# A change to a kernel

A Trainium2 kernel in raw Bass. Each change is traced through the code before it is run; then its result is given, and at the end why.

## The inputs

From the reference program:

~~~python
D_MODEL = 1024
BATCH = 1
SEQ = 512
DEPTH = 2
CHUNK = 64
SUB = 8
EPS = 1e-6
D_FF = 4 * D_MODEL
HALF_MIX = D_MODEL // 2
HG_DK = 128
HG_HEADS = HALF_MIX // 128
HG_DV = HALF_MIX // HG_HEADS
HG_KD = HG_HEADS * HG_DK
HG_VD = HG_HEADS * HG_DV
GLA_HEADS = HALF_MIX // 128
GLA_DV = HALF_MIX // GLA_HEADS
GLA_DK = GLA_DV // 2
GLA_KD = GLA_HEADS * GLA_DK
GLA_VD = GLA_HEADS * GLA_DV
GLA_GATE_RANK = 16
GLA_GATE_TEMP = 16.0
EVEN_SPLITS = (HG_KD, HG_KD, HG_VD, HG_VD, GLA_KD, GLA_KD, GLA_VD, GLA_VD, GLA_GATE_RANK)
EVEN_IN = 2 * HG_KD + 2 * HG_VD + 2 * GLA_KD + 2 * GLA_VD + GLA_GATE_RANK
EVEN_MIX = HG_VD + GLA_VD
MLA_HEADS = D_MODEL // 128
MLA_Q_RANK = 3 * D_MODEL // 8
MLA_KV_RANK = D_MODEL // 4
MLA_NOPE = 128
MLA_ROPE = 64
MLA_V = 128
ODD_SPLITS = (MLA_Q_RANK, MLA_KV_RANK, MLA_ROPE)
ODD_IN = MLA_Q_RANK + MLA_KV_RANK + MLA_ROPE
ROPE_THETA = 10000.0
Q_BLOCK = 128
MAX_POS_OFFSET = 8192
N_EVEN = (DEPTH + 1) // 2
N_ODD = DEPTH // 2
def setup_inputs(seed: int = 0) -> dict:
    key = jax.random.key(seed)
    ks = jax.random.split(key, 18)
    f32 = jnp.float32
    def dense(k, shape):
        return jax.random.normal(k, shape, f32) * shape[-2] ** -0.5
    def gain(k, shape):
        return 1.0 + 0.02 * jax.random.normal(k, shape, f32)
    x = jax.random.normal(ks[0], (BATCH, SEQ, D_MODEL), f32)
    offset = jax.random.randint(ks[1], (BATCH, 1), 0, MAX_POS_OFFSET, dtype=jnp.int32)
    positions = offset + jnp.arange(SEQ, dtype=jnp.int32)[None, :]
    return {
        'x': x,
        'positions': positions,
        'norm_gains': gain(ks[2], (DEPTH, 4, D_MODEL)),
        'ev_w_in': dense(ks[3], (N_EVEN, D_MODEL, EVEN_IN)),
        'hg_lb_table': 0.5 * jax.random.normal(ks[4], (N_EVEN + 1, HG_KD), f32),
        'gla_w_gate': dense(ks[5], (N_EVEN, GLA_GATE_RANK, GLA_KD)),
        'gla_b_gate': 0.1 * jax.random.normal(ks[6], (N_EVEN, GLA_KD), f32),
        'hg_out_norm': gain(ks[7], (N_EVEN, HG_DV)),
        'gla_out_norm': gain(ks[8], (N_EVEN, GLA_DV)),
        'ev_w_out': dense(ks[9], (N_EVEN, EVEN_MIX, D_MODEL)),
        'od_w_in': dense(ks[10], (N_ODD, D_MODEL, ODD_IN)),
        'mla_q_norm': gain(ks[11], (N_ODD, MLA_Q_RANK)),
        'mla_w_uq': dense(ks[12], (N_ODD, MLA_Q_RANK, MLA_HEADS * (MLA_NOPE + MLA_ROPE))),
        'mla_kv_norm': gain(ks[13], (N_ODD, MLA_KV_RANK)),
        'mla_w_ukv': dense(ks[14], (N_ODD, MLA_KV_RANK, MLA_HEADS * (MLA_NOPE + MLA_V))),
        'od_w_out': dense(ks[15], (N_ODD, MLA_HEADS * MLA_V, D_MODEL)),
        'mlp_w1': dense(ks[16], (DEPTH, D_MODEL, D_FF)),
        'mlp_w2': dense(ks[17], (DEPTH, D_FF, D_MODEL)),
    }
def setup_inputs(seed=0):
    import zlib
    import numpy as np
    out = dict(_drawn_inputs(seed))
    spreads = {}
    factors = {'hg_out_norm': 5.228, 'gla_out_norm': 5.345, 'mla_q_norm': 8.0, 'mla_kv_norm': 4.675}
    for name, (base, spread) in spreads.items():
        noise = np.random.default_rng([zlib.crc32(name.encode()), seed]).standard_normal(out[name].shape)
        drawn = base * np.exp(spread * noise) if base else spread * noise
        out[name] = __import__('jax').numpy.asarray(drawn.astype(out[name].dtype))
    for name, factor in factors.items():
        out[name] = (out[name] * factor).astype(out[name].dtype)
    return out
~~~

## The kernel

This version passes the check below. Parts that the changes do not touch are left out, as marked.

~~~python
from contextlib import ExitStack
import concourse.bass as bass
from concourse import mybir
ALU = mybir.AluOpType
ACT = mybir.ActivationFunctionType
F32 = mybir.dt.float32
F32R = mybir.dt.float32r
I32 = mybir.dt.int32
AX_X = mybir.AxisListType.X
P = 128
T = 512
D = 1024
KD = D // P
NT = T // P
F = 4 * D
GROUPS = F // D
EPS = 1e-6
EXP_MAX = -87.0
HEADS = 4
GLA_DK = 64
GATE_RANK = 16
GATE_TEMP = 16.0
LEVELS = 7
PAIRS = 7
Q_RANK_T, KV_RANK_T = 3, 2
MLA_HEADS = 8
NOPE, ROPE, VDIM = 128, 64, 128
SCALE = float(NOPE + ROPE) ** -0.5
MASKED = -1e30
HQ, HF, HI, HG, GQ, GK, GV, GR, GA = 0, 512, 1024, 1536, 2048, 2304, 2560, 3072, 3584
V_LB, V_BG, V_HGN, V_GLN, V_QN, V_KVN, V_ROWS = 64, 72, 74, 75, 76, 79, 81
STAGE, SPLIT = 2, 4
UNIT = KD * P
TWO_PI_A, TWO_PI_B, TWO_PI_C = 6.28125, 0.0019350051879882812, 3.0199159819567e-07
MAGIC = 12582912.0
PI_IN = 3.1415925
def trunk(nc, x, positions, norm_gains, ev_w_in, hg_lb_table, gla_w_gate, gla_b_gate, hg_out_norm,
          gla_out_norm, ev_w_out, od_w_in, mla_q_norm, mla_w_uq, mla_kv_norm, mla_w_ukv, od_w_out,
          mlp_w1, mlp_w2, rope_const, out):
    PACKS = [("gla", 0), ("gla", 1), ("hg", 0), ("hg", 1), ("hg", 2), ("hg", 3)]
    HEAD = [4, 5, 6, 7, 0, 1, 2, 3]
    PACK_OF = [0, 0, 1, 1, 2, 3, 4, 5]
    FIRST = [0, 2, 4, 5, 6, 7]
    def gate_col(o):
        return GR + (HEAD[o] - 4) * P if HEAD[o] >= 4 else HG + HEAD[o] * P
    def key_tiles(p):
        kind, a = PACKS[p]
        if kind == "gla":
            return [(("k", p), GK + a * P), (("q", p), GQ + a * P), (("z", p), None)]
        return [(("f", p), HF + a * P), (("q", p), HQ + a * P)]
    def value_tiles(p):
        kind, a = PACKS[p]
        return [(("v", o), (GV + (HEAD[o] - 4) * P) if kind == "gla" else HI + a * P)
                for o in range(8) if PACK_OF[o] == p]
    GATES = [(), (), (0, 1), (2, 3), (), (4,), (5,), (6, 7)]
    SLOTS = []
    late = []
    for st in range(8):
        values = value_tiles(st - 1) if 1 <= st < 7 else []
        turned = [(("w", o), None) for (_, o), _ in values]
        keys = key_tiles(st) if st < 6 else []
        gates = [(("g", o), gate_col(o)) for o in GATES[st]]
        first = (keys or gates)[:1]
        todo = values + first + turned + [t for t in gates + keys if t not in first]
        items = [(st - 1, lv) for lv in range(LEVELS + 2)] if 1 <= st < 7 else []
        groups = [(o, c) for o in range(8) if PACK_OF[o] == st - 2 for c in range(NT)] if st >= 2 else []
        if st == 7:
            todo += [(None, None)] * 2
        long_ = [i for i, (tile, col) in enumerate(todo) if col is not None or tile is None]
        n = len(long_)
        shares = [late] + [groups[a * len(groups) // n:(a + 1) * len(groups) // n] for a in range(n)]
        late = shares.pop()
        for i, (tile, col) in enumerate(todo):
            a = long_.index(i) if i in long_ else None
            its = [] if not a else items[(a - 1) * len(items) // (n - 1):a * len(items) // (n - 1)]
            SLOTS.append((tile, col, its, [] if a is None else shares[a],
                          st if i == len(todo) - 1 and st < 6 else None))
    SLOTS += [(None, None, [], late, None)] + [(None, None, [], [], None)] * 5
    OUTPUTS, SQUARES, SUMS, MIXES = [[[] for _ in SLOTS] for _ in range(4)]
    pending = [[], []]
    for i, (tile, col, _, groups, _) in enumerate(SLOTS):
        if col is not None or tile is None:
            OUTPUTS[i] = pending[0]
            pending = [pending[1], groups]
            for o, c in OUTPUTS[i]:
                if c == NT - 1:
                    SQUARES[i].append(o)
    square_slot = [i for i in range(len(SLOTS)) for _ in SQUARES[i]] + [len(SLOTS) - 2]
    for o in range(8):
        gap = min(square_slot[o + 1] - square_slot[o], 3)
        MIXES[square_slot[o] + gap].append(o)
        SUMS[square_slot[o] + gap - 1].append(o)
    def rows(w, c0, c1):
        return w[:, c0:c1].rearrange("(k p) c -> p k c", p=P)
    units = []
    tile_of_unit = []
    tile_no = {}
    unit_no = {}
    def add_tile(name, unit=None):
        tile_no[name] = len(tile_no)
        if unit is not None:
            tile_of_unit[unit] = tile_no[name]
    def add_unit(name, loads):
        unit_no[name] = len(units)
        units.append(loads)
        tile_of_unit.append(None)
        return unit_no[name]
    for k in range(KD):
        add_tile(("x", k))
    w = ev_w_in[0]
    add_tile(("ga", 0), add_unit(("ga", 0), [((KD, GATE_RANK), 0, GATE_RANK, rows(w, GA, GA + GATE_RANK))]))
    for tile, col, *_ in SLOTS:
        if tile is not None:
            add_tile(tile, None if col is None else add_unit(tile, [((KD, P), 0, P, rows(w, col, col + P))]))
    for m in range(KD):
        add_tile(("eo", m), add_unit(("eo", m), [((KD, P), 0, P, rows(ev_w_out[0], m * P, (m + 1) * P))]))
        if m >= 1:
            add_tile(("x2", m - 1))
    add_tile(("x2", KD - 1))
    def add_mlp(layer):
        for g in range(GROUPS):
            for m in range(2 * KD):
                add_tile(("mlp", layer, g, m), add_unit(("mlp", layer, g, m), None))
    add_mlp(0)
    w = od_w_in[0]
    LATENTS = [3, 4, 0, 1, 2]
    for m in LATENTS:
        add_tile(("oi", m), add_unit(("oi", m), [((KD, P), 0, P, rows(w, m * P, (m + 1) * P))]))
    R0, RH = 5 * P, ROPE // 2
    add_tile(("oi", 5), add_unit(("oi", 5), [((KD, P), c, c + ROPE, rows(w, R0, R0 + ROPE)) for c in (0, ROPE)]))
    add_tile(("oi", 6), add_unit(("oi", 6), [((KD, P), c + d, c + d + RH, rows(w, R0 + RH - d, R0 + 2 * RH - d))
                                             for c in (0, ROPE) for d in (0, RH)]))
    w = mla_w_ukv[0].rearrange("(k p) (h c) -> k p h c", p=P, c=NOPE + VDIM)
    for what, c0 in (("mv", NOPE), ("mk", 0)):
        for g in range(2):
            u = add_unit((what, g), [((KV_RANK_T, 4 * P), None, k, w[k, :, 4 * g:4 * g + 4, c0:c0 + P])
                                     for k in range(KV_RANK_T)])
            for j in range(4):
                add_tile((what, g, j), u)
    w = mla_w_uq[0]
    for a in range(MLA_HEADS // 2):
        c = 2 * a * (NOPE + ROPE)
        u = add_unit(("qn", a), [((Q_RANK_T, 2 * P), hh * P, (hh + 1) * P, rows(w, c + hh * 192, c + hh * 192 + NOPE))
                                 for hh in range(2)])
        add_tile(("qn", a, 0), u)
        add_tile(("qn", a, 1), u)
        loads = [((Q_RANK_T, 2 * P), hh * ROPE, (hh + 1) * ROPE, rows(w, c + hh * 192 + NOPE, c + (hh + 1) * 192))
                 for hh in range(2)]
        for hh in range(2):
            r0 = c + hh * 192 + NOPE
            loads += [((Q_RANK_T, 2 * P), P + hh * ROPE + d, P + hh * ROPE + d + RH,
                       rows(w, r0 + RH - d, r0 + 2 * RH - d)) for d in (0, RH)]
        u = add_unit(("qr", a), loads)
        add_tile(("qr", a, 0), u)
        add_tile(("qr", a, 1), u)
    for m in range(KD):
        add_tile(("oo", m), add_unit(("oo", m), [((KD, P), 0, P, rows(od_w_out[0], m * P, (m + 1) * P))]))
    add_mlp(1)
    for m in range(2 * NT):
        add_tile(("out", m))
    n_units = len(units)
    loaded = []
    for u, loads in enumerate(units):
        loaded.append((loaded[u - STAGE] if u >= STAGE else 0) + 16 * (1 if loads is None else len(loads)))
    def unit_size(u):
        return UNIT if units[u] is None else units[u][0][0][0] * units[u][0][0][1]
    with ExitStack() as ctx:
        def sb(name, shape, dt=F32, scope=ctx):
            return scope.enter_context(nc.sbuf_tensor(name, shape, dt))
        def sem(name):
            return ctx.enter_context(nc.semaphore(name))
        xT = sb("xT", [P, KD, T])
        h_hi = sb("h_hi", [P, KD, T], F32R)
        h_lo = sb("h_lo", [P, KD, T], F32R)
        a_hi = sb("a_hi", [P, KD, T], F32R)
        a_lo = sb("a_lo", [P, KD, T], F32R)
        y = sb("y", [P, KD, T])
        stage = sb("stage", [P, STAGE, UNIT])
        w_hi = sb("w_hi", [P, SPLIT, UNIT], F32R)
        w_lo = sb("w_lo", [P, SPLIT, UNIT], F32R)
        ident = sb("ident", [P, P])
        ones = sb("ones", [P, P])
        eps = sb("eps", [P, 1])
        masks = sb("masks", [P, PAIRS, P])
        vec = sb("vec", [P, V_ROWS])
        lbt = sb("lbt", [P, 6, HEADS])
        w_gate = sb("w_gate", [GATE_RANK, HEADS * GLA_DK])
        ropec = sb("ropec", [P, 2])
        sq = sb("sq", [P, 2, T])
        tmp = sb("tmp", [P, 2, T])
        rinv = sb("rinv", [P, 2, T])
        with ExitStack() as s1:
            x_tok = sb("x_tok", [P, NT, D], F32, s1)
            vrows = sb("vrows", [V_ROWS, P], F32, s1)
        with ExitStack() as s2:
            vbuf = sb("vbuf", [P, 4, T], F32, s2)
            xl = sb("xl", [P, LEVELS, T], F32, s2)
            dec = sb("dec", [P, 3, T], F32, s2)
            q_sb = sb("q_sb", [P, 2, T], F32, s2)
            k_sb = sb("k_sb", [P, 2, T], F32, s2)
            b_sb = sb("b_sb", [P, T], F32, s2)
            qe0 = sb("qe", [P, T], F32, s2)
            ke = sb("ke", [P, T], F32, s2)
            e_last = sb("e_last", [P, 2, NT], F32, s2)
            a_sb = sb("a_sb", [P, 4, P], F32, s2)
            ke_t = sb("ke_t", [P, NT - 1, P], F32, s2)
            state = sb("state", [P, NT - 1, P], F32, s2)
            t_f = sb("t_f", [P, T], F32, s2)
            t_g = sb("t_g", [P, T], F32, s2)
            ga_t = sb("ga_t", [GATE_RANK, T], F32, s2)
        with ExitStack() as s3:
            v_tok = sb("v_tok", [P, NT, D], F32, s3)
            kr = sb("kr", [P, T], F32, s3)
            cosd = sb("cosd", [P, T], F32, s3)
            sind = sb("sind", [P, T], F32, s3)
            ang = sb("ang", [P, T], F32, s3)
            qn = sb("qn", [P, 2, 2, T], F32, s3)
            qr = sb("qr", [P, 2, T], F32, s3)
            prob = sb("prob", [P, 3, T], F32, s3)
            p_t = sb("p_t", [P, NT, T], F32, s3)
            pos_i = p_t[:, 0, :].bitcast(I32)
            mask_q = sb("mask_q", [P, P], F32, s3)
            mask_k = sb("mask_k", [P, P], F32, s3)
            stat = sb("stat", [P, 3, 4 * MLA_HEADS], F32, s3)
        xls = [xl[:, :, :], xT[:, 0:LEVELS, :]]
        qes = [qe0[:, :], xT[:, LEVELS, :]]
        qs = [q_sb[:, 0, :], q_sb[:, 1, :], y[:, 6, :]]
        ks = [k_sb[:, 0, :], k_sb[:, 1, :], y[:, 7, :]]
        GATE_SLOTS = 6
        acc, squares = qn[:, 0, 0, :], [qn[:, 1, 0, :], qn[:, 0, 1, :]]
        ms_in, eps_in, r_in = prob[:, 2, :], prob[:, 0, :], prob[:, 1, :]
        bank = [ctx.enter_context(nc.psum_tensor(f"bank{b}", [P, T], F32)) for b in range(2)]
        pp = [ctx.enter_context(nc.psum_tensor(f"pp{b}", [P, 8, P], F32)) for b in range(2)]
        po = ctx.enter_context(nc.psum_tensor("po", [P, T], F32))
        misc = ctx.enter_context(nc.psum_tensor("misc", [P, T], F32))
        s_bank = [pp[0][:, 0:4, :], pp[0][:, 4:8, :], pp[1][:, 0:4, :]]
        s_bank = [v.rearrange("p a b -> p (a b)") for v in s_bank]
        t_bank = [pp[1][:, 4:8, :], misc[:, :].rearrange("p (a b) -> p a b", a=4)]
        x_in = [sem(f"x_in{i}") for i in range(4)]
        vec_in, consts_ready, vec_done = sem("vec_in"), sem("consts_ready"), sem("vec_done")
        vec_ready, pos_in, out_stored = sem("vec_ready"), sem("pos_in"), sem("out_stored")
        stage_in = [sem(f"stage_in{s}") for s in range(STAGE)]
        hi_ready, lo_ready = sem("hi_ready"), sem("lo_ready")
        tile_done = sem("tile_done")
        act_chain, dve_chain, pool_chain = sem("act_chain"), sem("dve_chain"), sem("pool_chain")
        x_ready = sem("x_ready")
        y_ready = {j: sem(f"y_ready{j}") for j in (1, 3, 5, 7)}
        sum_done = [sem(f"sum_done{j}") for j in range(8)]
        x_odd = sem("x_odd")
        ms_ready, y_scaled, x_new, sq_x = sem("ms_ready"), sem("y_scaled"), sem("x_new"), sem("sq_x")
        sq_ready = [sem(f"sq_ready{j}") for j in range(9)]
        sq_used = [sem(f"sq_used{j}") for j in range(9)]
        r_ready = [sem(f"r_ready{j}") for j in range(9)]
        h_f32, h_high, h_ready = sem("h_f32"), sem("h_high"), sem("h_ready")
        f_sig, f_gate, f_log, b_ready = sem("f_sig"), sem("f_gate"), sem("f_log"), sem("b_ready")
# ... lines 256 to 277 left out
        def says(name, s, value):
            read[tile_no[name]] = (s, value)
# ... lines 280 to 300 left out
        def wait_read(eng, n):
            eng.wait_ge(*read[n])
        def wait_bank(eng, n, i=None):
            if i is None:
                if n >= 2:
                    wait_read(eng, n - 2)
            else:
                s, value = read[n - 2]
                eng.wait_ge(s, value + KD * (i - 1))
        def wait_tile(eng, n, i=0):
            eng.wait_ge(tile_done, n + 1 + 16 * i)
        def split_high(act, u, i=0):
            if u >= n_units:
                return
            act.wait_ge(stage_in[u % STAGE], loaded[u] + 16 * (16 // STAGE) * i)
            if u >= SPLIT:
                act.wait_ge(tile_done, tile_of_unit[u - SPLIT] + 1 + 16 * i)
            n = unit_size(u)
            nc.scalar.copy(w_hi[:, u % SPLIT, 0:n], stage[:, u % STAGE, 0:n]).then_inc(hi_ready, 1)
        def split_low(dve, u, i=0):
            if u >= n_units:
                return
            dve.wait_ge(hi_ready, u + 1 + 16 * i)
            n = unit_size(u)
            nc.vector.tensor_tensor(w_lo[:, u % SPLIT, 0:n], stage[:, u % STAGE, 0:n],
                                    w_hi[:, u % SPLIT, 0:n].bitcast(F32), ALU.subtract).then_inc(lo_ready, 1)
        AHEAD_HI, AHEAD_LO = SPLIT, SPLIT - 1
        class Chain:
            def __init__(self, eng, s):
                self.eng, self.sem, self.n = eng, s, 0
            def link(self, ins, i=0, per=0):
                self.n += 1
                ins.then_inc(self.sem, 1)
                self.eng.wait_ge(self.sem, self.n + per * i)
        def halves(ap, L):
            return ap.rearrange("p (b h j) -> p b h j", h=2, j=L)
        def gain(layer, n, k):
            c = (layer * 4 + n) * KD + k
            return vec[:, c:c + 1]
# ... lines 340 to 345 left out
            def stage_free(u, i=0):
                if u >= STAGE:
                    sp.wait_ge(hi_ready, u - STAGE + 1 + 16 * i)
                    sp.wait_ge(lo_ready, u - STAGE + 1 + 16 * i)
            def load(u):
                stage_free(u)
                for shape, c0, c1, src in units[u]:
                    size = shape[0] * shape[1]
                    slot = stage[:, u % STAGE, 0:size].rearrange("p (k c) -> p k c", k=shape[0])
                    if c0 is None:
                        dst = slot[:, c1, :].rearrange("p (h c) -> p h c", c=P)
                    else:
                        dst = slot[:, :, c0:c1]
                    sp.dma_start(dst, src).then_inc(stage_in[u % STAGE], 16)
# ... lines 360 to 385 left out
        def _(pool):
# ... lines 387 to 394 left out
            for lv in range(2, LEVELS):
                L = 64 >> lv
# ... lines 397 to 404 left out
            for p in range(len(PACKS)):
                pool.wait_ge(b_ready, p + 1)
                for lv in range(LEVELS + 1):
# ... lines 408 to 410 left out
                    L = 64 >> lv
                    if lv < LEVELS:
                        ref = halves(b_sb[:, :], L)[:, :, 0, L - 1:L]
                    else:
                        L = P // 2
# ... lines 416 to 422 left out
            def add_squares(j):
                for m in range(1, KD - 2):
                    pool.wait_ge(sq_ready[j], m + 1)
                    if m >= 2:
                        pool.wait_ge(sq_used[j], m - 1)
                    nc.gpsimd.tensor_tensor(acc, acc, squares[m % 2], ALU.add).then_inc(sq_used[j], 1)
            def residual(step, every=1):
                if step == 0:
                    pool.wait_ge(x2_ready, KD)
                for k in range(0, KD, every):
                    pool.wait_ge(y_scaled, step * KD + k + 1)
                    nc.gpsimd.tensor_tensor(xT[:, k, :], xT[:, k, :], y[:, k, :], ALU.add).then_inc(x_new, 1)
            def square_residual(step):
                pool.wait_ge(x_new, (step + 1) * KD)
                for k in range(KD):
                    ch.link(nc.gpsimd.tensor_tensor(squares[1] if k else acc, xT[:, k, :], xT[:, k, :], ALU.mult))
                    if k:
                        ins = nc.gpsimd.tensor_tensor(acc, acc, squares[1], ALU.add)
                        if k < KD - 1:
                            ch.link(ins)
                ins.then_inc(sq_x, 1)
# ... lines 444 to 494 left out
            def inv_rms(src, width, slot, ready):
                ch.link(nc.scalar.activation(rinv[:, slot, :], src, ACT.Ln, bias=eps[:, 0:1], scale=1.0 / width))
                nc.scalar.activation(rinv[:, slot, :], rinv[:, slot, :], ACT.Exp, scale=-0.5).then_inc(ready, 1)
# ... lines 498 to 515 left out
            def y_square(j, ys, m):
                act.wait_ge(y_ready[j], ys + m + 1)
                if m == 0 and j >= 3:
                    act.wait_ge(sum_done[j - 1], 1)
                if m >= 3:
                    act.wait_ge(sq_used[j], m - 2)
                nc.scalar.activation(acc if m == 0 else squares[m % 2], y[:, m, :], ACT.Square).then_inc(sq_ready[j], 1)
            def post_norm(j):
                if j in (1, 5):
                    act.wait_ge(sum_done[j], 1)
                    inv_rms(misc[:, :], D, 1, r_ready[j])
                else:
                    act.wait_ge(ms_ready, {3: 2, 7: 6}[j])
                    ch.link(nc.scalar.activation(rinv[:, 1, :], rinv[:, 1, :], ACT.Ln))
                    nc.scalar.activation(rinv[:, 1, :], rinv[:, 1, :], ACT.Exp, scale=-0.5).then_inc(r_ready[j], 1)
            def scaled_high(step, layer, which, hs):
                for k in range(KD):
                    act.wait_ge(x_new, step * KD + k + 1)
                    nc.scalar.activation(h_hi[:, k, :], xT[:, k, :], ACT.Copy, scale=gain(layer, which, k)).then_inc(h_high, 1)
            def pump(u, i=0):
                split_high(act, u + AHEAD_HI, i)
# ... lines 537 to 564 left out
            def sigmoid(t, clamped, ready):
                act.wait_ge(*clamped)
                ch.link(nc.scalar.activation(t, t, ACT.Exp, scale=-1.0))
                ch.link(nc.scalar.activation(t, t, ACT.Ln, bias=1.0))
                nc.scalar.activation(t, t, ACT.Exp, scale=-1.0).then_inc(ready, 1)
# ... lines 570 to 602 left out
            def head_square(o):
                act.wait_ge(o_done, o + 1)
                if o >= 1:
                    act.wait_ge(o_sum, o)
                    act.wait_ge(mix_ready, o)
                nc.scalar.activation(sq[:, 0, :], po[:, :], ACT.Square).then_inc(o_sq, 1)
                nc.scalar.activation(sq[:, 1, :], po[:, :], ACT.Copy).then_inc(o_read, 1)
            def head_norm(o):
                act.wait_ge(o_sum, o + 1)
                if o >= 1:
                    act.wait_ge(mix_f32, o)
                inv_rms(misc[:, :], P, 0, o_rinv)
            def head_high(o):
                act.wait_ge(mix_f32, o + 1)
                nc.scalar.copy(a_hi[:, HEAD[o], :], sq[:, 1, :]).then_inc(mix_high, 1)
# ... lines 618 to 636 left out
            def linear_out(name, j):
                for m in range(KD):
                    if m >= 1:
                        y_square(j, 0, m - 1)
                    wait_tile(act, tile_no[(name, m)])
                    pump(unit_no[(name, m)])
                y_square(j, 0, KD - 1)
                post_norm(j)
# ... lines 645 to 684 left out
            def inv_root(v, ready):
                ch.link(nc.scalar.activation(v, v, ACT.Ln))
                nc.scalar.activation(v, v, ACT.Exp, scale=-0.5).then_inc(ready, 1)
            def latent_high(i):
                act.wait_ge(h_f32, KD + i + 1)
                nc.scalar.copy((a_hi if i < KV_RANK_T else h_hi)[:, LATENTS[i], :], tmp[:, i % 2, :]).then_inc(h_high, 1)
# ... lines 691 to 713 left out
            def q_evacuate(a):
                if a == 1:
                    act.wait_ge(rope_ready, 1)
                for hh in range(2):
                    n = tile_no[("qn", a, hh)]
                    wait_tile(act, n)
                    nc.scalar.activation(qn[:, a % 2, hh, :], bank[n % 2][:, :], ACT.Copy,
                                         scale=SCALE).then_inc(qn_ready, 1)
                pump(unit_no[("qn", a)])
                wait_tile(act, tile_no[("qr", a, 1)])
                pump(unit_no[("qr", a)])
            def att_out(h):
                act.wait_ge(pv_done, h + 1)
                nc.scalar.copy(a_hi[:, h, :], po[:, :]).then_inc(att_high, 1)
# ... lines 728 to 747 left out
        def _(dve):
            ch = Chain(dve, dve_chain)
            def pump(u, i=0):
                split_low(dve, u + AHEAD_LO, i)
# ... lines 752 to 802 left out
            def decayed(p, lv):
# ... lines 804 to 809 left out
                if lv < LEVELS:
                    L = 64 >> lv
# ... lines 812 to 823 left out
            def clamp(what, i):
                n = tile_no[(what, i)]
                wait_tile(dve, n)
                if what == "f":
                    dve.wait_ge(b_ready, i)
                    nc.vector.tensor_scalar(t_f[:, :], bank[n % 2][:, :], EXP_MAX, None, ALU.max).then_inc(f_clamped, 1)
                else:
                    dve.wait_ge(f_gate, 2)
                    if i >= 1:
                        dve.wait_ge(gate_ready, i)
                    nc.vector.tensor_scalar(t_g[:, :], bank[n % 2][:, :], EXP_MAX, None, ALU.max).then_inc(g_clamped, 1)
# ... lines 835 to 854 left out
            def cumulate(p):
                dve.wait_ge(f_log, p + 1)
                dve.wait_ge(f_gate, p + 1)
                for c in range(NT):
                    s = slice(c * P, (c + 1) * P)
                    ins = nc.vector.tensor_tensor_scan(b_sb[:, s], ones[:, :], t_f[:, s], 0.0, ALU.mult, ALU.add)
                ins.then_inc(b_ready, 1)
            def head_gate(o):
                dve.wait_ge(o_rinv, o + 1)
                g = V_HGN if HEAD[o] < 4 else V_GLN
                ch.link(nc.vector.scalar_tensor_tensor(out=sq[:, 1, :], in0=sq[:, 1, :], scalar=vec[:, g:g + 1],
                                                       in1=rinv[:, 0, :], op0=ALU.mult, op1=ALU.mult))
                dve.wait_ge(gate_ready, o + 1)
                nc.vector.tensor_tensor(sq[:, 1, :], sq[:, 1, :], y[:, o % GATE_SLOTS, :], ALU.mult).then_inc(mix_f32, 1)
            def head_low(o):
                dve.wait_ge(mix_high, o + 1)
                nc.vector.tensor_tensor(a_lo[:, HEAD[o], :], sq[:, 1, :], a_hi[:, HEAD[o], :].bitcast(F32),
                                        ALU.subtract).then_inc(mix_ready, 1)
            def update_state(p):
                dve.wait_ge(kv_done, p + 1)
                kv = misc[:, 0:(NT - 1) * P].rearrange("p (c d) -> p c d", c=NT - 1)
                ch.link(nc.vector.tensor_copy(state[:, 0, :], kv[:, 0, :]))
                for cc in range(1, NT - 1):
                    ins = nc.vector.scalar_tensor_tensor(
                        out=state[:, cc, :], in0=state[:, cc - 1, :], scalar=e_last[:, p % 2, cc:cc + 1],
                        in1=kv[:, cc, :], op0=ALU.mult, op1=ALU.add)
                    if cc < NT - 2:
                        ch.link(ins)
                ins.then_inc(state_ready, 1)
# ... lines 884 to 914 left out
            def linear_out(name, j):
                for m in range(KD):
                    n = tile_no[(name, m)]
                    wait_tile(dve, n)
                    nc.vector.tensor_copy(y[:, m, :], bank[n % 2][:, :]).then_inc(y_ready[j], 1)
                    pump(unit_no[(name, m)])
                    for k in ([m - 1] if m >= 1 else []) + ([m] if m == KD - 1 else []):
                        if name == "eo":
                            n = tile_no[("x2", k)]
                            wait_tile(dve, n)
                            nc.vector.tensor_copy(xT[:, k, :], bank[n % 2][:, :]).then_inc(x2_ready, 1)
# ... lines 926 to 981 left out
            def rotate(n_plain, n_swapped, scale, dst, ready, done):
                wait_tile(dve, n_plain)
                nc.vector.scalar_tensor_tensor(out=dst, in0=bank[n_plain % 2][:, :], scalar=scale, in1=cosd[:, :],
                                               op0=ALU.mult, op1=ALU.mult).then_inc(rot_read, 1)
                wait_tile(dve, n_swapped)
                if done:
                    dve.wait_ge(ready, done)
                nc.vector.scalar_tensor_tensor(out=ang[:, :], in0=bank[n_swapped % 2][:, :], scalar=scale, in1=sind[:, :],
                                               op0=ALU.mult, op1=ALU.mult).then_inc(rot_read, 1)
                wait_read(dve, n_swapped)
                nc.vector.tensor_tensor(dst, dst, ang[:, :], ALU.add).then_inc(ready, 1)
# ... lines 993 to 1022 left out
            def q_evacuate(a):
                wait_tile(dve, tile_no[("qn", a, 1)])
                pump(unit_no[("qn", a)])
                rotate(tile_no[("qr", a, 0)], tile_no[("qr", a, 1)], SCALE, qr[:, a % 2, :], qr_ready, a)
                pump(unit_no[("qr", a)])
            def att_out(h):
                dve.wait_ge(att_high, h + 1)
                nc.vector.tensor_tensor(a_lo[:, h, :], po[:, :], a_hi[:, h, :].bitcast(F32),
                                        ALU.subtract).then_inc(att_ready, 1)
# ... lines 1032 to 1062 left out
        def _(pe):
            def mm3(dst, wh, wl, xh, xl_, first, last):
                nc.tensor.matmul(dst, wh, xl_, start=first, stop=False)
                nc.tensor.matmul(dst, wl, xh, start=False, stop=False)
                return nc.tensor.matmul(dst, wh, xh, start=False, stop=last)
            def slot(u, cols):
                n = unit_size(u)
                return (w_hi[:, u % SPLIT, 0:n].rearrange("p (k c) -> p k c", c=cols),
                        w_lo[:, u % SPLIT, 0:n].rearrange("p (k c) -> p k c", c=cols))
            def feature_tile(u, n, src_hi, src_lo, ready=None, base=0, i=None, kt=KD, k0=0, cols=P, c0=0, width=P, order=None):
                wh, wl = slot(u, cols)
                pe.wait_ge(lo_ready, u + 1 + (0 if i is None else 16 * (i - 1)))
                wait_bank(pe, n, i)
                for j, k in enumerate(order or range(kt)):
                    if ready is not None:
                        pe.wait_ge(ready, base + j + 1)
                    c = slice(c0, c0 + width)
                    ins = mm3(bank[n % 2][0:width, :], wh[:, k, c], wl[:, k, c], src_hi[:, k0 + k, :],
                              src_lo[:, k0 + k, :], j == 0, j == kt - 1)
                ins.then_inc(tile_done, 1)
            def tile_pair(u, n, hs, cols=(P, P)):
                for d in range(2):
                    pe.wait_ge(lo_ready, u + d + 1)
                    wait_bank(pe, n + d)
                for k in range(KD):
                    pe.wait_ge(h_ready, hs + k + 1)
                    for d in range(2):
                        wh, wl = slot(u + d, cols[d])
                        ins = mm3(bank[(n + d) % 2][0:cols[d], :], wh[:, k, :], wl[:, k, :], h_hi[:, k, :], h_lo[:, k, :],
                                  k == 0, k == KD - 1)
                        if k == KD - 1:
                            ins.then_inc(tile_done, 1)
            def sum_squares(j, k, total=KD, dst=misc, first=None, last=None):
                pe.wait_ge(sq_ready[j], k + 1)
                nc.tensor.matmul(dst[:, :], ones[:, :], sq[:, k % 2, :], start=(k == 0 if first is None else first),
                                 stop=(k == total - 1 if last is None else last)).then_inc(sq_used[j], 1)
            def norm_sums(j):
                for k in range(KD):
                    sum_squares(j, k)
            def output_sum(j):
                pe.wait_ge(sq_used[j], KD - 3)
                nc.tensor.matmul(misc[:, :], ones[:, :], acc, start=True, stop=False)
                for m in (KD - 2, KD - 1):
                    pe.wait_ge(sq_ready[j], m + 1)
                    ins = nc.tensor.matmul(misc[:, :], ones[:, :], squares[m % 2], start=False, stop=m == KD - 1)
                ins.then_inc(sum_done[j], 1)
            def residual_sum(j):
                pe.wait_ge(sq_x, j // 2)
                nc.tensor.matmul(s_bank[0], ones[:, :], acc, start=True, stop=True).then_inc(sum_done[j], 1)
# ... lines 1112 to 1142 left out
            def head_rows(o):
                w_ = P if HEAD[o] < 4 else GLA_DK
                first = (o - FIRST[PACK_OF[o]]) * w_
                return slice(first, first + w_)
            def pairs(o, c):
# ... lines 1148 to 1153 left out
                for lv in range(2):
                    L = 64 >> lv
# ... lines 1156 to 1177 left out
            def head_sum(o):
                pe.wait_ge(o_sq, o + 1)
                pe.wait_ge(*misc_read[-1])
                misc_read.append((o_rinv, o + 1))
                nc.tensor.matmul(misc[:, :], ones[:, :], sq[:, 0, :], start=True, stop=True).then_inc(o_sum, 1)
            def transpose_keys(p):
                pe.wait_ge(xl_ready, (p + 1) * (LEVELS + 2))
                if misc_read:
                    pe.wait_ge(*misc_read[-1])
                misc_read.append((ket_ready, p + 1))
                for c in range(NT - 1):
                    ins = nc.tensor.transpose(misc[:, c * P:(c + 1) * P], ke[:, c * P:(c + 1) * P], ident[:, :])
                ins.then_inc(ket_done, 1)
            def chunk_states(p):
                heads = [o for o in range(8) if PACK_OF[o] == p]
                pe.wait_ge(ket_ready, p + 1)
                pe.wait_ge(v_ready, heads[-1] + 1)
                pe.wait_ge(*misc_read[-1])
                misc_read.append((state_ready, p + 1))
                for c in range(NT - 1):
                    s = slice(c * P, (c + 1) * P)
                    for o in heads:
                        r = head_rows(o)
                        ins = nc.tensor.matmul(misc[r, s], ke_t[:, c, r], vbuf[:, o % 4, s], start=True, stop=True)
                ins.then_inc(kv_done, 1)
# ... lines 1203 to 1232 left out
                def group(g, i=None):
                    n, u = n0 + 2 * KD * g, u0 + 2 * KD * g
                    if g == 0:
                        tile_pair(u, n, hs)
                    for m in range(2 if g == 0 else 0, KD):
                        feature_tile(u + m, n + m, h_hi, h_lo, i=i)
                    for m in range(KD, 2 * KD):
                        ready = hid_ready[layer] if m == KD else None
                        feature_tile(u + m, n + m, a_hi, a_lo, ready, KD * (g if i is None else i), i)
# ... lines 1242 to 1278 left out
            def project_q(a):
                for what in ("qn", "qr"):
                    for hh in range(2):
                        feature_tile(unit_no[(what, a)], tile_no[(what, a, hh)], h_hi, h_lo,
                                     h_ready if a == 0 else None, 3 * KD + 2, kt=Q_RANK_T, cols=2 * P, c0=hh * P)
# ... lines 1284 to 1299 left out
            def transposes(j):
                pe.wait_ge(prob_ready, j + 1)
                if j >= 2:
                    pe.wait_ge(pt_ready, j - 1)
                for kb in range(j % 4 + 1):
                    ins = nc.tensor.transpose(t_bank[j % 2][:, kb, :], prob[:, j % 3, kb * P:(kb + 1) * P], ident[:, :])
                ins.then_inc(pt_done, 1)
            def values(h):
                pe.wait_ge(pt_ready, 4 * h + 4)
                if h >= 1:
                    pe.wait_ge(att_ready, h)
                for kb in range(NT):
                    ins = nc.tensor.matmul(po[:, kb * P:T], v_tok[:, kb, h * P:(h + 1) * P], p_t[:, kb, kb * P:T],
                                           start=(kb == 0), stop=(kb == NT - 1))
                ins.then_inc(pv_done, 1)
# ... lines 1315 to 1341 left out
_INS = ["x", "positions", "norm_gains", "ev_w_in", "hg_lb_table", "gla_w_gate", "gla_b_gate", "hg_out_norm",
        "gla_out_norm", "ev_w_out", "od_w_in", "mla_q_norm", "mla_w_uq", "mla_kv_norm", "mla_w_ukv", "od_w_out",
        "mlp_w1", "mlp_w2"]
def kernel(**inputs):
# ... lines 1346 to 1350 left out
    rope_const = np.stack([np.tile(inv_freq, 4), np.tile(sign, 2)], axis=1).astype(np.float32)
# ... lines 1352 to 1354 left out
    args = [nc.dram_tensor(n, a.shape, mybir.dt.from_np(a.dtype), kind="ExternalInput").ap() for n, a in arrays.items()]
    out = nc.dram_tensor("out_0", (1, T, D), F32, kind="ExternalOutput").ap()
# ... lines 1357 to 1360 left out
~~~

## The check

Each version is built for the chip and then run in the instruction-level simulator with its race detector on. The run must end, and the outputs must be finite and agree with the reference within bounds. A version can fail by a data race, a semaphore race, a deadlock, NaN or inf, wrong values, a read of memory that it has not written, or a refusal by the build. The simulator fills memory that was never written with NaN and refuses most reads of bytes that still belong to an earlier tile. The race detector takes semaphore waits and drains, with what follows from them, as order. Queue order serves between TensorE's matmuls and transposes, except in the row-tile case below; on another engine it does not order a compute instruction's write after an earlier compute instruction's read, whatever the distance. It also counts as data races, when nothing orders them, two engines on one PSUM bank and 32-partition quadrant, reads included; two matmuls from different row tiles of one tiling mode into one bank and quadrant; and two Pool instructions in which different Q7 cores both read or both write the same 16 partitions, the cores being counted from each operand's start partition. A wait on an engine's compute instruction covers its earlier compute instructions. Most reads of SBUF or PSUM bytes last written under another tensor's name are refused, padding included.

## Change 1, to the kernel above

~~~diff
--- before.py
+++ after.py
@@ -52,7 +52,7 @@
         kind, a = PACKS[p]
         return [(("v", o), (GV + (HEAD[o] - 4) * P) if kind == "gla" else HI + a * P)
                 for o in range(8) if PACK_OF[o] == p]
-    GATES = [(), (), (0, 1), (2, 3), (), (4,), (5,), (6, 7)]
+    GATES = [(), (), (), (0, 1), (2, 3), (4,), (5, 6), (7,)]
     SLOTS = []
     late = []
     for st in range(8):
~~~

### Trace

1. The diff has one hunk, the list `GATES`. Heads 0,1 move from stage 2 to 3, heads 2,3 from 3 to 4, head 4 stays in 5, head 5 stays in 6, head 6 moves from 7 to 6, and head 7 stays in 7. This touches `SLOTS`, hence tile and unit numbers, bank parity, `OUTPUTS`, `SQUARES`, `SUMS`, `MIXES`, and the waits on `gate_ready`, `mix_f32` and `mix_ready`.

2. Slots by hand after the change.
   - Stage 0: 0 to 2. Stage 1: 3 to 9.
   - Stage 2: v2, v3, f2, w2, w3, q2 at 10 to 15.
   - Stage 3: v4, f3, w4, g0, g1, q3 at 16 to 21.
   - Stage 4: v5, f4, w5, g2, g3, q4 at 22 to 27.
   - Stage 5: v6, f5, w6, g4, q5 at 28 to 32.
   - Stage 6: v7, g5, w7, g6 at 33 to 36.
   - Stage 7: g7 and two empty slots at 37 to 39.
   - Six more give 46 slots, as before. The smallest `n` is 2, in stage 0, so `n - 1` never divides by zero.

3. Group shares. Stage 2 has n = 4 and 8 groups: slots 11, 12 and 15 get two each, and two go late to slot 16. Outputs come two long slots later, so head 0 finishes at 16 and head 1 at 19. Continuing, `square_slot` = 16, 19, 22, 25, 31, 36, 39, 42, with 44 appended. Gaps are 3 except the last, 2. `MIXES` fall at 19, 22, 25, 28, 34, 39, 42, 44 and `SUMS` at 18, 21, 24, 27, 33, 38, 41, 43. All indices lie below 46.

4. Is every gate produced before its consumer? `head_gate` has `dve.wait_ge(gate_ready, o + 1)`. Gate slots are 19, 20, 25, 26, 31, 34, 36, 37. Heads 1, 3, 4, 5, 6, 7 mix at 22, 28, 34, 39, 42, 44, strictly later. Heads 0 and 2 mix at 19 and 25, the very slots of g0 and g2. The old list had mixes at 20, 24, 27, 30, 34, 38, 41, 44 against gates at 15, 16, 21, 22, 31, 34, 36, 37, so no such tie existed.

5. What does the tie need? On VectorE, `clamp("g", 0)` and the finishing product must precede `head_gate(0)`. On ScalarE, `sigmoid` for g0 must precede `head_high(0)`, which waits `act.wait_ge(mix_f32, o + 1)`. If a slot evacuates its tile first, the chain is clamp, sigmoid, product, gate, high, low, and it ends. If mixes come first, VectorE waits for its own later instruction for ever. The loops over `SLOTS` that set this order are left out, so the question stays open. The printed VectorE `linear_out` evacuates its tile before the lagging work; ScalarE's does `y_square` for the previous tile before `wait_tile`, though it evacuates nothing there.

6. Does the same-slot square make a cycle? `head_square(1)` at 19 waits `mix_ready` 1, from `head_low(0)` at 19. The old list had mix 1 and square 2 both at 24, so mix before square is already the slot order.

7. Can gate storage be overwritten early? Gate 6 reuses `y[:, 0, :]` at slot 36, and gate 7 `y[:, 1, :]` at 37. Heads 0 and 1 mixed at 19 and 22. `head_low` waits `mix_high`, which follows `mix_f32`, so the old reads are complete before VectorE goes on. Slots 6 and 7 of `y`, used by `qs` and `ks`, are never gate slots.

8. Value slots: `vbuf[:, o % 4, s]` is refilled by v4, v5, v6, v7 at 16, 22, 28, 33, and heads 0 to 3 end at 16, 19, 22, 25. Each refill but v4, which shares slot 16 with head 0's last outputs, follows its last reader in slot order.

9. Could denser groups exhaust `a_sb` (four places)? Slots 11, 12, 15 hold 2 + 2 + 2. Outputs of slot 11 fall in slot 15. With outputs first, four are outstanding. With pairs first, TensorE needs only the two `pp` places, freed by VectorE's reads of older groups, then reaches the outputs. The printed sizes leave no cycle; `pairs`, `outputs` and `scores` are partly unseen.

10. Stage 6 now splits pack 5's nine items between slots 34 and 36. Head 7's first group is at 38, later than both. The `f_gate` wait of 2 in `clamp` concerns packs 0 and 1, whose tiles end at slot 9, so later gates satisfy it more easily.

11. Tile numbers and bank parity are derived from `SLOTS`, and `wait_bank` uses `read[n - 2]`; relative order within each kind of tile is kept, so counts such as `gate_ready` o + 1 still match.

12. Weighing: the only serious threat is a hang at slot 19, if a slot mixes before it evacuates. The riskiest access is `head_gate(0)` reading `y[:, 0, :]`, guarded by `dve.wait_ge(gate_ready, o + 1)`. Evacuation first is the likelier order, so a pass is forecast narrowly, with deadlock as the alternative.

Verdict before the run: it passes the check (chance of passing: 57 in 100).

### Result

The version passed the check.

## Why change 1 passed

A near version deadlocked:

~~~text
DeadlockException: Deadlock detected!
simulate(): machine quiescent with 48 timeline(s) still parked — deadlock:
  core 0 I-135: parked on SemWait { wait: SyncWait { sync_type: semaphore, id: 113, ant_name: Some("lo_ready"), wait_mode: sem_ge_imm, wait_value: Some(26), wait_reg: None }, receive_overhead_ns: 0 }
  core 0 I-1430: parked on SemWait { wait: SyncWait { sync_type: semaphore, id: 191, ant_name: Some("mix_f32"), wait_mode: sem_ge_imm, wait_value: Some(4), wait_reg: None }, receive_overhead_ns: 8 }
[cut]
~~~

From that version to this one:

~~~diff
--- before.py
+++ after.py
@@ -53,5 +53,5 @@
         return [(("v", o), (GV + (HEAD[o] - 4) * P) if kind == "gla" else HI + a * P)
                 for o in range(8) if PACK_OF[o] == p]
-    GATES = [(), (), (0,), (1,), (2,), (3, 4), (5, 6), (7,)]
+    GATES = [(), (), (), (0, 1), (2, 3), (4,), (5, 6), (7,)]
     SLOTS = []
     late = []
~~~

The easy place to break is a head mixed in a slot earlier than the one that makes its gate. `MIXES` follows the slots where the groups fall, which `GATES` shifts too, so nothing makes a gate come before its mix except `dve.wait_ge(gate_ready, o + 1)` in `head_gate`. That line protects the data, and the new list keeps it satisfiable. Gates fall at slots 19, 20, 25, 26, 31, 34, 36, 37 and mixes at 19, 22, 25, 28, 34, 39, 42, 44: no gate comes after its mix.

The near version has `(2,), (3, 4)` for stages 4 and 5. Its g3 is at slot 30. Head 3's last group is at slot 22, so its square is at 25 and, with the gap capped at 3, its mix at 28. VectorE, in order, then waits at slot 28 for a fourth `gate_ready` that needs its own clamp at slot 30. The message agrees: `mix_f32` is awaited at 4, which `head_high(3)` asks for. The `lo_ready` wait at 26 is likely the load of unit 27 in `stage_free`, held because VectorE stopped splitting. Moving gate 3 to stage 4 puts g3 at slot 26. The rule comes from the code.

On a chip. No chip run of this version is shown, and a pass in the simulator leaves that open.

The trace in hindsight. The forecast was right. Step 4 decided it, by setting gate slots against mix slots. 

Steps 5 and 9 rested on left-out lines, and step 12 on the guess "Evacuation first is the likelier order". The pass settles the ties of heads 0 and 2. The near run supports it: its g2 and the mix of head 2 both fall at slot 25, yet its `mix_f32` wait stands at 4, so head 2 most likely got through. The pass also settles the `a_sb` doubt of step 9 for this list, in the simulator.

To carry over. When a list that places producers in slots is changed while consumer slots are computed from other work, recompute both and check for each index that the producer comes no later than the in-order engine's wait. Where they share a slot, find the order within the slot.
